# A change to a kernel

A Trainium2 kernel in Tile. Each change is traced through the code before it is run; then its result is given, and at the end why.

## The inputs

From the reference program:

~~~python
D_MODEL = 1024
BATCH = 1
SEQ = 256
DEPTH = 2
N_MIXERS = 2
N_HEADS = 16
HEAD_DIM = D_MODEL // N_HEADS
BLOCK_Q = 128
POOL_WINDOWS = (2, 4, 8, 16)
N_POOL_GROUPS = len(POOL_WINDOWS)
POOL_GROUP = D_MODEL // N_POOL_GROUPS
D_FF = 2816
PLE_DIM = 256
EPS = 1e-6
kernel_name = "hybrid_stickbreak_pool_macaron"
_drawn_inputs = setup_inputs
def setup_inputs(seed: int = 0) -> dict:
    key = jax.random.key(seed)
    ks = iter(jax.random.split(key, 32))
    n_a = (DEPTH + 1) // 2
    n_b = DEPTH // 2
    f32 = jnp.float32
    def w(shape, fan_in):
        return jax.random.normal(next(ks), shape, f32) * fan_in ** -0.5
    def gain(shape):
        return 1.0 + 0.05 * jax.random.normal(next(ks), shape, f32)
    return {
        "x": jax.random.normal(next(ks), (BATCH, SEQ, D_MODEL), f32),
        "p": jax.random.normal(next(ks), (DEPTH, BATCH, SEQ, PLE_DIM), f32),
        "norm_ffn1": gain((DEPTH, D_MODEL)),
        "w_ffn1_gu": w((DEPTH, D_MODEL, 2 * D_FF), D_MODEL),
        "w_ffn1_down": w((DEPTH, D_FF, D_MODEL), D_FF),
        "norm_mix": gain((DEPTH, D_MODEL)),
        "w_qkv": w((n_a, D_MODEL, 3 * D_MODEL), D_MODEL),
        "q_norm": gain((n_a, HEAD_DIM)),
        "k_norm": gain((n_a, HEAD_DIM)),
        "w_o": w((n_a, D_MODEL, D_MODEL), D_MODEL),
        "w_pool_in": w((n_b, D_MODEL, D_MODEL), D_MODEL),
        "w_pool_grp": w((n_b, N_POOL_GROUPS, POOL_GROUP, POOL_GROUP), POOL_GROUP),
        "pool_scale": gain((n_b, D_MODEL)),
        "norm_ffn2": gain((DEPTH, D_MODEL)),
        "w_ffn2_gu": w((DEPTH, D_MODEL, 2 * D_FF), D_MODEL),
        "w_ffn2_down": w((DEPTH, D_FF, D_MODEL), D_FF),
        "norm_ple": gain((DEPTH, D_MODEL)),
        "w_ple_gate": w((DEPTH, D_MODEL, D_MODEL), D_MODEL),
        "w_ple_proj": w((DEPTH, PLE_DIM, D_MODEL), PLE_DIM),
    }
def setup_inputs(seed=0):
    import zlib
    import numpy as np
    out = dict(_drawn_inputs(seed))
    spreads = {}
    factors = {'q_norm': 4.678,
     'k_norm': 5.097,
     'norm_ffn2': 2.755,
     'norm_ple': 24.031,
     'pool_scale': 3.589}
    for name, (base, spread) in spreads.items():
        noise = np.random.default_rng([zlib.crc32(name.encode()), seed]).standard_normal(out[name].shape)
        drawn = base * np.exp(spread * noise) if base else spread * noise
        out[name] = __import__('jax').numpy.asarray(drawn.astype(out[name].dtype))
    for name, factor in factors.items():
        out[name] = (out[name] * factor).astype(out[name].dtype)
    return out
~~~

## The kernel

This version passes the check below. Parts that the changes do not touch are left out, as marked.

~~~python
from contextlib import ExitStack
import numpy as np
import concourse.bacc as bacc
import concourse.bass as bass
import concourse.tile as tile
from concourse import mybir
from concourse._compat import with_exitstack
from concourse.bass_utils import run_bass_kernel_spmd
F32 = mybir.dt.float32
F32R = mybir.dt.float32r
AF = mybir.ActivationFunctionType
ALU = mybir.AluOpType
P = 128
D = 1024
S = 256
DEPTH = 2
NC = D // P
DFF = 2816
NFF = DFF // P
NPAIR = 8
EPS = 1e-6
FIRST = ((0, 1), (1, 2), (2, 4), (4, 6), (6, 8))
MASKED = -float(2.0**100)
UNIT = 16 * P
WINDOWS = (2, 4, 8, 16)
PAD = 16
G_NORM = 0
G_POOL = 64
G_QK = 72
G_COLS = 74
UNITS_FFN = NFF + NFF // 2
UNITS_PLE = 5
# ... lines 33 to 48 stand in the diff
    ("mixer", 0): "ppppapvp",
    ("ffn2", 0): "apppvavv",
    ("ple", 0): "paaaaaaa",
    ("ffn1", 1): "ppvvpppv",
# ... lines 53 to 70 stand in the diff
    PSUM = bass.MemoryType.PSUM
    const = ctx.enter_context(tc.tile_pool(name="const", bufs=1))
    wpool = ctx.enter_context(tc.tile_pool(name="wpool", bufs=3))
# ... lines 74 to 80 stand in the diff
        return f"{s}_{uid[0]}"
    def bank(tag):
        return psum.tile([P, 512], F32, tag=tag, bufs=bufs_of[tag], name=name(tag))
# ... lines 84 to 90 stand in the diff
        return ap.bitcast(F32)
    def dup(ap):
        return ap.unsqueeze(1).to_broadcast([P, 2, S])
    raw, split = {}, {}
    def load(u):
        if u >= UNITS or u in raw:
            return
        t = wpool.tile([P, UNIT], F32, tag="raw", name=name("raw"))
        if u == 0:
            for a, b in FIRST:
                lo, hi = (G_COLS if a else 0) + a * S, G_COLS + b * S
                nc.sync.dma_start(gx[:, lo:hi], gxT[:, lo:hi])
                c = slice(a * UNIT // 8, b * UNIT // 8)
# ... lines 104 to 109 left out
        raw[u] = t
    def divide(u, only=None):
# ... lines 112 to 116 left out
                wpool.tile([P, UNIT], F32R, tag="wh", name=name("wh")),
                wpool.tile([P, UNIT], F32R, tag="wl", name=name("wl")),
            )
        h, lo = split[u]
        pieces, on_dve, on_pool = SPLIT.get(u, (2, 0, 0))
        cuts = [(i * UNIT // pieces, (i + 1) * UNIT // pieces) for i in range(pieces)]
        if u == 0:
            cuts = [(a * UNIT // 8, b * UNIT // 8) for a, b in FIRST]
        for i, (a, b) in enumerate(cuts):
# ... lines 126 to 132 left out
            eng = nc.gpsimd if i >= len(cuts) - on_pool else nc.vector
            eng.tensor_sub(lo[:, c], raw[u][:, c], f(h[:, c]))
    newest = [0]
    def unit(u):
        newest[0] = u
        for v in range(u, u + 4):
            load(v)
        divide(u)
        divide(u + 1)
        return split[u]
    def ahead():
        divide(newest[0] + 2)
    def tile_of(u0, i):
        h, lo = unit(u0 + i // 16)
        c = slice((i % 16) * P, (i % 16 + 1) * P)
        return h[:, c], lo[:, c]
    def mm3(out, w, x, start, stop):
        (wh, wl), (xh, xl) = w, x
        mm(out, wh, xh, start, False)
        mm(out, wh, xl, False, False)
        mm(out, wl, xh, False, stop)
    means = const.tile([P, S], F32R, name="means")
    meanw = means[:, :P]
    nc.vector.memset(f(means), 1.0 / D)
    gx = act.tile([P, G_COLS + NC * S], F32, name="gx")
    g = gx[:, :G_COLS]
    x = gx[:, G_COLS:].rearrange("p (c s) -> p c s", c=NC)
# ... lines 160 to 175 stand in the diff
    band = const.tile([P, 4, P + PAD + P], F32R, name="band")
    band_low = const.tile([P, 4, PAD], F32R, name="band_low")
    def mixer_constants():
        def build(dst, fills):
            t = tmp.tile([P, P + PAD], F32, tag="cb", bufs=1, name=name("cb"))[:, :P]
            nc.gpsimd.memset(t, fills[0])
            for pat, op, fill in fills[1:]:
# ... lines 183 to 186 left out
            for d in dst:
                nc.gpsimd.tensor_copy(d, t)
        build([ident], [1.0, (-1, ALU.is_ge, 0.0), (1, ALU.is_ge, 0.0)])
# ... lines 190 to 217 left out
    acc = r = None
    def begin_norm():
        nonlocal xx, xh, xl, acc
        xx = act.tile([P, 2, NC, S], F32R, tag="xx", bufs=2, name=name("xx"))
        xh, xl = xx[:, 0], xx[:, 1]
        acc = tmp.tile([P, S], F32, tag="acc", name=name("acc"))
    def norm_chunk(which, layer, d, first, pooled=False, squares=True, sqs=None):
# ... lines 225 to 230 left out
        if first:
            nc.gpsimd.tensor_mul(acc, x[:, d], x[:, d])
        elif squares:
            last = d == (1 if pooled else NC - 1)
            on = SQUARE[sqs][d] if sqs is not None else "p"
            tag = "sq" + on
            sq = tmp.tile([P, S], F32, tag=tag, bufs=1, name=name("sq"))
            if on == "a":
                nc.scalar.activation(sq, x[:, d], AF.Square)
            else:
                (nc.gpsimd if on == "p" else nc.vector).tensor_mul(sq, x[:, d], x[:, d])
            (nc.vector if last else nc.gpsimd).tensor_add(acc, acc, sq)
    def rsqrt_newton(y, v, bias, w, tag):
        t = tmp.tile([P, w], F32, tag=tag + "t", name=name("t"))
        nc.vector.tensor_mul(t, y, y)
# ... lines 246 to 252 stand in the diff
        al = tmp.tile([P, S], F32R, tag="al", bufs=1, name=name("al"))
        with tc.high_priority():
            last = nc.scalar.activation(ah, acc, AF.Copy)
# ... lines 256 to 264 stand in the diff
                tables = nc.scalar.preload_act_table_set("natural_log_exp_and_others")
            with tc.issue_after(tables.ins):
# ... lines 267 to 284 stand in the diff
        two = isinstance(out, list)
        for i in halves:
            dst = out[i][:, :S] if two else out[:, i * S : (i + 1) * S]
            for k in order:
                mm3(
# ... lines 290 to 299 stand in the diff
            self.banks = [next_bank(), next_bank()]
        def step(self, n=NC):
            for k in self.order[self.done :][:n]:
# ... lines 303 to 308 stand in the diff
            opening = opening or Opening(u0, (xh, xl), list(range(NC)))
            opening.step()
            statistics()
        with tc.tile_pool(name=name("ffn"), bufs=1) as pool:
            hx = pool.tile([P, 2, NFF, S], F32R, name=name("hx"))
            hh, hl = hx[:, 0], hx[:, 1]
            def gated(j, ps):
                s = tmp.tile([P, S], F32, tag="s", name=name("s"))
# ... lines 317 to 319 left out
                nc.scalar.activation(hh[:, j], s, AF.Copy)
                nc.vector.tensor_sub(hl[:, j], s, f(hh[:, j]))
            waiting = list(enumerate(opening.banks)) if n else []
# ... lines 323 to 325 left out
            for j in range(opened, NFF):
# ... lines 327 to 336 left out
                waiting.append((j, ps))
# ... lines 338 to 344 left out
                ahead()
                if j == 4 and aside is not None:
# ... lines 347 to 349 left out
            for d in range(NC):
                ps = next_bank()
                for k in range(NFF):
                    w = tile_of(u0 + NFF, d * NFF + k)
                    mm3(ps[:, :S], w, (hh[:, k], hl[:, k]), k == 0, k == NFF - 1)
                t = tmp.tile([P, S], F32, tag="s", name=name("s"))
                with tc.high_priority():
                    nc.vector.scalar_tensor_tensor(
                        out=t, in0=ps[:, :S], scalar=0.5, in1=r_ffn, op0=ALU.mult, op1=ALU.mult
                    )
# ... lines 360 to 460 stand in the diff
                    ks = slice(kt * P, kt * P + P)
                    z = z.rearrange("p (a b) -> p a b", a=2)[:, :, : keys[1]]
                    mm(z, kh[:, ks], q[:, :, kt * P :], True, False)
                    mm(z, kh[:, ks], ql[:, :, kt * P :], False, False)
# ... lines 465 to 484 stand in the diff
                for part in (sph, spl):
                    mm(za[:, :, P:], neg, pair(part, late_keys), False, False)
# ... lines 487 to 598 stand in the diff
        with tc.tile_pool(name=name("pool"), bufs=1) as pool:
# ... lines 600 to 623 stand in the diff
                    c = slice((2 * gi + half) * P, (2 * gi + half + 1) * P)
                    o = half * S
                    first = ps[:, o : o + P + PAD]
                    mm(first, uh[:, 0, c], band[:, gi, : P + PAD], half == 0, False)
                    mm(first, ul[:, 0, c], band[:, gi, : P + PAD], False, False)
                    mm(ps[:, o : o + PAD], uh[:, 0, c], band_low[:, gi], False, False)
                    mm(ps[:, o + P : o + S], uh[:, 1, c], band[:, gi, P + PAD :], False, False)
                    mm(
                        ps[:, o + P : o + S], ul[:, 1, c], band[:, gi, P + PAD :], False, half == 1
                    )
                h = pool.tile([P, 2, S], F32R, tag="ph", bufs=4, name=name("ph"))
                lo = pool.tile([P, 2, S], F32R, tag="pl", bufs=4, name=name("pl"))
                v = ps.rearrange("p (a b) -> p a b", a=2)
                with tc.high_priority():
                    nc.scalar.activation(h, v, AF.Copy)
                    nc.vector.tensor_sub(lo, v, f(h))
                parts[gi] = (h, lo)
            def group(gi):
                ps = next_bank()
                wh, wl = unit(ug)
                h, lo = parts[gi]
                for half in range(2):
                    for k in range(2):
                        c0 = (gi * 2 + k) * S + half * P
                        c = slice(c0, c0 + P)
                        mm3(
                            ps[:, half * S : (half + 1) * S], (wh[:, c], wl[:, c]),
                            (h[:, k], lo[:, k]), k == 0, k == 1,
                        )
                for half in range(2):
                    d = 2 * gi + half
                    with tc.high_priority():
                        nc.vector.scalar_tensor_tensor(
                            out=x[:, d], in0=ps[:, half * S : (half + 1) * S],
                            scalar=g[:, G_POOL + d : G_POOL + d + 1], in1=x[:, d],
                            op0=ALU.mult, op1=ALU.add,
                        )
# ... lines 661 to 679 stand in the diff
            opening.step(1)
            group(1)
            opening.step(1)
            group(0)
        return ug + 1, opening
    eh = el = None
    def load_embedding(layer):
        nonlocal eh, el
        p = wpool.tile([P, 2, S], F32, tag="raw", name=name("p"))
        nc.sync.dma_start(p, pT[:, layer])
        eh = act.tile([P, 2, S], F32R, tag="eh", name=name("eh"))
        el = act.tile([P, 2, S], F32R, tag="el", name=name("el"))
        nc.scalar.activation(eh, p, AF.Copy)
        return nc.gpsimd.tensor_sub(el, p, f(eh))
    def embedding_of(u0, pool):
        proj = pool.tile([P, NC, S], F32, name=name("proj"))
        def some(*which):
            for i in which:
                wh, wl = unit(u0)
                ps = next_bank()
                for half in range(2):
                    for k in range(2):
                        c0 = k * D + (2 * i + half) * P
                        c = slice(c0, c0 + P)
                        mm3(
                            ps[:, half * S : (half + 1) * S], (wh[:, c], wl[:, c]),
                            (eh[:, k], el[:, k]), k == 0, k == 1,
                        )
                nc.scalar.activation(
                    proj[:, 2 * i : 2 * i + 2].rearrange("p a b -> p (a b)"), ps, AF.Copy
                )
        return proj, some
    def embed(u0, proj, after):
        xs = (xh, xl)
        opening = Opening(u0, xs, list(range(NC)))
        first = opening.banks
        opening.step(5)
        statistics()
# ... lines 718 to 720 left out
        half = S // 2
        for i in range(4):
# ... lines 723 to 727 left out
            parts = [(0, 2, 0, S)]
            if after is None and i == 3:
                parts = [(0, 1, 0, S), (1, 1, 0, half), (1, 1, half, S)]
# ... lines 731 to 748 left out
    with tc.manual_schedule(engines={mybir.EngineType.PE, mybir.EngineType.SP}):
# ... lines 750 to 755 left out
        for layer in range(DEPTH):
            def rest_of_squares():
                for d in range(4, NC):
                    sq = tmp.tile([P, S], F32, tag="sqv", bufs=1, name=name("sq"))
                    nc.vector.tensor_mul(sq, x[:, d], x[:, d])
                    nc.vector.tensor_add(acc, acc, sq)
            def aside():
                loaded = load_embedding(layer)
                with tc.issue_after(loaded.ins):
                    if layer == 0:
                        mixer_constants()
                    else:
                        pool_constants()
            def norm_after(which, layer, part):
                return lambda d, first: norm_chunk(which, layer, d, first, sqs=part)
            u = ffn(
# ... lines 772 to 784 stand in the diff
                u = ffn(
                    2 * layer + 1, u, norm_after(3, layer, ("ffn2", layer)), opening=opening
                )
                if layer + 1 < DEPTH:
                    u = embed(u, proj, norm_after(0, layer + 1, ("ple", layer)))
                else:
                    u = embed(u, proj, None)
        assert u == UNITS
def _tiles(w):
    k, m = w.shape
    return w.reshape(k // P, P, m // P, P).transpose(2, 1, 0, 3)
def _pairs(w, order=None):
    t = _tiles(w)
    if order is not None:
        t = t[order]
    n = t.shape[0] // 2
    return t.reshape(n, 2, P, -1).transpose(0, 2, 1, 3).reshape(n, P, UNIT)
def _stream(tiles):
    flat = tiles.transpose(1, 0, 2).reshape(P, -1, UNIT)
    return flat.transpose(1, 0, 2)
def _embed_unit(w):
    return w.reshape(2, P, D).transpose(1, 0, 2).reshape(1, P, UNIT)
def _by_chunk(unit):
    return unit.reshape(1, P, 2, NC, P).transpose(0, 1, 3, 2, 4).reshape(1, P, UNIT)
def _ffn_units(gu, down):
    order = [t + half * NFF for t in range(NFF) for half in range(2)]
    return [_pairs(gu, order), _stream(_tiles(down).reshape(NC, P, -1))]
def _weights(a):
    parts = []
    for i in range(DEPTH):
        parts += _ffn_units(a["w_ffn1_gu"][i], a["w_ffn1_down"][i])
        if i == 0:
# ... lines 817 to 829 stand in the diff
            parts.append(w.transpose(3, 0, 2, 1, 4).reshape(4, P, UNIT))
            w = a["w_pool_grp"][i // 2]
            parts.append(w.reshape(4, 2, P, S).transpose(2, 0, 1, 3).reshape(1, P, UNIT))
        parts += _ffn_units(a["w_ffn2_gu"][i], a["w_ffn2_down"][i])
        parts.append(_pairs(a["w_ple_gate"][i]))
    return np.ascontiguousarray(np.concatenate(parts, axis=0))
def _gains(a):
    cols = []
    for n in ("norm_ffn1", "norm_mix", "norm_ffn2", "norm_ple"):
        which = ("norm_ffn1", "norm_mix", "norm_ffn2", "norm_ple").index(n)
        assert which * DEPTH * NC == len(cols)
        order = a[n].reshape(DEPTH * NC, P)
        cols += [order[i] for i in range(DEPTH * NC)]
    cols += list(a["pool_scale"][0].reshape(NC, P))
    for n in ("q_norm", "k_norm"):
        cols.append(np.concatenate([a[n][0], a[n][0]]))
    return np.ascontiguousarray(np.stack(cols, axis=1))
# ... lines 847 to 867 left out
~~~

## The check

Each version is built for the chip and then run in the instruction-level simulator with its race detector on. The run must end, and the outputs must be finite and agree with the reference within bounds. A version can fail by a data race, a semaphore race, a deadlock, NaN or inf, wrong values, a read of memory that it has not written, or a refusal by the build. The simulator fills memory that was never written with NaN and refuses most reads of bytes that still belong to an earlier tile. Tile gives a tile its slot at its first write; tiles of one tag take their slots in the order in which the code first writes them, while other ready work may be reordered; a deadlock over slots is found when the kernel is built. The race detector takes semaphore waits and drains, with what follows from them, as order. Queue order serves between TensorE's matmuls and transposes, except in the row-tile case below; on another engine it does not order a compute instruction's write after an earlier compute instruction's read, whatever the distance. It also counts as data races, when nothing orders them, two engines on one PSUM bank and 32-partition quadrant, reads included; two matmuls from different row tiles of one tiling mode into one bank and quadrant; and two Pool instructions in which different Q7 cores both read or both write the same 16 partitions, the cores being counted from each operand's start partition. A wait on an engine's compute instruction covers its earlier compute instructions. Most reads of SBUF or PSUM bytes last written under another tensor's name are refused, padding included.

## Change 1, to the kernel above

~~~diff
--- before.py
+++ after.py
@@ -33,16 +33,16 @@
 UNITS = (2 * UNITS_FFN + UNITS_PLE) * DEPTH + 16 + 5
 SPLIT = {
     0: (4, 0, 0), 1: (4, 0, 4), 2: (4, 1, 0), 3: (4, 2, 1), 30: (4, 0, 3), 31: (2, 0, 1),
-    32: (2, 0, 2), 34: (4, 0, 4), 35: (4, 0, 4), 36: (2, 0, 1), 37: (4, 1, 2), 38: (2, 0, 2),
-    41: (4, 0, 4), 42: (4, 0, 3), 43: (4, 0, 3), 44: (4, 0, 4), 45: (4, 0, 3), 46: (4, 0, 3),
-    47: (4, 0, 4), 48: (4, 1, 3), 49: (4, 0, 0), 50: (4, 0, 0), 51: (4, 0, 0), 52: (4, 0, 1),
-    53: (4, 0, 4), 55: (4, 0, 4), 80: (4, 0, 0), 81: (4, 1, 3), 82: (4, 0, 4), 83: (4, 1, 0),
-    84: (4, 1, 0), 85: (4, 0, 0), 86: (4, 0, 0), 87: (4, 0, 0), 88: (4, 0, 0), 89: (4, 0, 0),
-    90: (4, 0, 0), 91: (4, 0, 0), 117: (2, 0, 1), 119: (2, 0, 1), 120: (4, 0, 1),
-    121: (4, 0, 0), 122: (4, 0, 0), 123: (4, 0, 0), 124: (4, 0, 0), 125: (4, 0, 0),
-    126: (4, 0, 0), 127: (4, 0, 0), 129: (4, 0, 0), 130: (4, 0, 0), 131: (4, 0, 0),
-    156: (4, 0, 0), 157: (2, 0, 1), 158: (2, 0, 1), 159: (2, 0, 1), 160: (4, 1, 2),
-    161: (4, 0, 4), 162: (4, 0, 4),
+    32: (2, 0, 2), 33: (4, 0, 0), 34: (4, 0, 0), 35: (4, 0, 0), 36: (4, 0, 0), 37: (4, 0, 0),
+    38: (4, 0, 0), 39: (4, 0, 0), 40: (4, 0, 0), 41: (4, 0, 0), 42: (4, 0, 0), 43: (4, 0, 0),
+    44: (4, 0, 0), 45: (4, 0, 0), 46: (4, 0, 0), 47: (4, 0, 0), 48: (4, 0, 0), 49: (4, 0, 0),
+    50: (4, 0, 0), 51: (4, 0, 0), 52: (4, 0, 0), 53: (4, 0, 0), 55: (4, 0, 0), 80: (4, 0, 0),
+    81: (4, 1, 3), 82: (4, 0, 4), 83: (4, 1, 0), 84: (4, 1, 0), 85: (4, 0, 0), 86: (4, 0, 0),
+    87: (4, 0, 0), 88: (4, 0, 0), 89: (4, 0, 0), 90: (4, 0, 0), 91: (4, 0, 0), 117: (2, 0, 1),
+    119: (2, 0, 1), 120: (4, 0, 1), 121: (4, 0, 0), 122: (4, 0, 0), 123: (4, 0, 0),
+    124: (4, 0, 0), 125: (4, 0, 0), 126: (4, 0, 0), 127: (4, 0, 0), 129: (4, 0, 0),
+    130: (4, 0, 0), 131: (4, 0, 0), 156: (4, 0, 0), 157: (2, 0, 1), 158: (2, 0, 1),
+    159: (2, 0, 1), 160: (4, 1, 2), 161: (4, 0, 4), 162: (4, 0, 4),
 }
 SQUARE = {
     ("ffn1", 0): "aavvavpv",
@@ -53,18 +53,12 @@
     ("mixer", 1): "aaaaaapa",
     ("ffn2", 1): "ppppapvv",
 }
-SP_HIGH = ("vv", "vv", "vv", "vv", "vv", "vv", "aa", "va")
-SP_LOW = ("pv", "pp", "pp", "pp", "pp", "pp", "ps", "pv")
-W_HIGH = ("vv", "vv", "vv", "vv", "vv", "vv", "vv", "av")
-W_LOW = ("ps", "ps", "pv", "pv", "ps", "ps", "ps", "pv")
-SQ_LOW = "vppvvvvv"
-K_LOW = "pvvvppvv"
-URGENT = ("exp", "o", "pw", "qk", "sp")
-ITER = "G Q0 N A S C Q1 X"
-DRAIN = (
-    "W00 W03 G4 W02 N S5 C6 W01 W04 W10 W11 W12 W13 G5 "
-    "S6 C7 W20 W21 G6 W14 W05 S7 W25 W06 W15 G7 W16 W23 W24"
-)
+HEADS = """
+q00 q01 q02 q03 q04 q05 N q06 q07 k00 k01 k02 k03 k04 k05 k06 k07
+v00 v01 v02 v03 T0 v04 v05 C0 v06 v07 q10 q11 S0 T1 q12 q13 C1 G0 q14 q15 q16 q17
+S1 T2 k10 k11 C2 G1 k12 k13 k14 k15 S2 T3 k16 k17 C3 G2 v10 v11 v12 v13 S3 T4 v14 v15 C4 G3
+v16 v17 E0 E1 S4 T5 W0 E2 C5 G4 E3 W1 S5 T6 W2 C6 G5 W3 W4 S6 T7 W5 C7 G6 W6 S7 G7 W7
+"""
 @with_exitstack
 def trunk(ctx: ExitStack, tc: tile.TileContext, gxT, pT, wts, outT):
     nc = tc.nc
@@ -74,7 +68,7 @@
     act = ctx.enter_context(tc.tile_pool(name="act", bufs=1))
     tmp = ctx.enter_context(tc.tile_pool(name="tmp", bufs=2))
     psum = ctx.enter_context(tc.tile_pool(name="psum", bufs=1, space=PSUM))
-    bufs_of = {"mm": 3, "z": 3, "st": 1, "o": 1}
+    bufs_of = {"mm": 4, "z": 2, "st": 1, "o": 1}
     uid = [0]
     def name(s):
         uid[0] += 1
@@ -84,7 +78,7 @@
     turn = [0]
     def next_bank():
         turn[0] += 1
-        return bank("z" if turn[0] % 2 else "mm")
+        return bank("z" if turn[0] % 3 == 1 else "mm")
     def mm(out, lhsT, rhs, start, stop):
         nc.tensor.matmul(out, lhsT, rhs, start=start, stop=stop, skip_group_check=True)
     def f(ap):
@@ -160,16 +154,13 @@
     load(0)
     meanc = const.tile([P, 1], F32, name="meanc")
     nc.vector.memset(meanc, 1.0 / D)
-    blkw = const.tile([P, P], F32R, name="blkw")
-    nc.gpsimd.memset(f(blkw), 0.0)
-    for i in range(2):
-        nc.gpsimd.memset(f(blkw[64 * i : 64 * i + 64, 64 * i : 64 * i + 64]), 1.0 / 64)
     warm = bank("o")
     for _ in range(18):
         mm(warm[:, :S], meanw, means, True, True)
     eps = const.tile([P, 1], F32, name="eps")
     nc.gpsimd.memset(eps, EPS)
     ident = const.tile([P, P], F32R, name="ident")
+    identity = f(ident)
     tri = const.tile([P, P], F32R, name="tri")
     neg = const.tile([P, P], F32R, name="neg")
     mask = const.tile([P, 2, P], F32R, name="mask")
@@ -246,7 +237,7 @@
         nc.vector.scalar_tensor_tensor(out=t, in0=v, scalar=bias, in1=t, op0=ALU.add, op1=ALU.mult)
         nc.vector.tensor_scalar(out=t, in0=t, scalar1=-0.5, scalar2=1.5, op0=ALU.mult, op1=ALU.add)
         nc.vector.tensor_mul(y, y, t)
-    def statistics(columns=False):
+    def statistics():
         nonlocal r
         st = bank("st")
         ah = tmp.tile([P, S], F32R, tag="ah", bufs=1, name=name("ah"))
@@ -256,9 +247,6 @@
             nc.vector.tensor_sub(al, acc, f(ah))
         mm(st[:, :S], meanw, ah, True, False)
         mm(st[:, :S], meanw, al, False, True)
-        if columns:
-            for t in range(2):
-                mm(st[:, S + t : S + t + 1], acc[:, t * P : (t + 1) * P], meanc, True, True)
         r = tmp.tile([P, S], F32, tag="r", name=name("r"))
         with tc.high_priority():
             with tc.issue_after(last.ins):
@@ -267,18 +255,6 @@
                 nc.scalar.activation(r, st[:, :S], AF.Ln, bias=eps)
             nc.scalar.activation(r, r, AF.Exp, scale=-0.5)
             rsqrt_newton(r, st[:, :S], EPS, S, "r")
-        if not columns:
-            return None
-        ms = st[:, S : S + 2]
-        rc = tmp.tile([P, 2], F32, tag="rc", bufs=1, name="rc")
-        nc.scalar.activation(rc, ms, AF.Ln, bias=eps)
-        nc.scalar.activation(rc, rc, AF.Exp, scale=-0.5)
-        rsqrt_newton(rc, ms, EPS, 2, "rc")
-        epsms = tmp.tile([P, S], F32, tag="epsms", bufs=1, name="epsms")
-        nc.vector.tensor_scalar(
-            out=epsms, in0=st[:, :S], scalar1=EPS, scalar2=EPS, op0=ALU.add, op1=ALU.mult
-        )
-        return rc, epsms
     def project(u, out, src, order=range(NC), halves=(0, 1), start=None, stop=None):
         start = order[0] if start is None else start
         stop = order[-1] if stop is None else stop
@@ -290,10 +266,6 @@
                     dst, tile_of(u, i * 8 + k), (src[0][:, k], src[1][:, k]),
                     (two or i == 0) and k == start, k == stop,
                 )
-    def project_late(u, out, src, order, late):
-        a, b = order[: NC - late], order[NC - late :]
-        project(u, out, src, a, start=order[0], stop=order[-1])
-        project(u, out, src, b, start=order[0], stop=order[-1])
     class Opening:
         def __init__(self, u0, src, order):
             self.us, self.src, self.order, self.done = (u0, u0 + 1), src, order, 0
@@ -303,6 +275,38 @@
                 for u, out in zip(self.us, self.banks):
                     project(u, out, self.src, (k,), start=self.order[0], stop=self.order[-1])
                 self.done += 1
+    def project_tokens(u0, ps, chunks):
+        for k in chunks:
+            wh, wl = unit(u0 + k // 4)
+            w = slice(k % 4 * 512, k % 4 * 512 + 512)
+            for t in range(2):
+                c = slice(t * P, (t + 1) * P)
+                mm(ps[t], xh[:, k, c], wh[:, w], k == 0, False)
+                mm(ps[t], xh[:, k, c], wl[:, w], False, False)
+                mm(ps[t], xl[:, k, c], wh[:, w], False, k == NC - 1)
+    def token_scales():
+        st = bank("st")
+        for t in range(2):
+            mm(st[:, t : t + 1], acc[:, t * P : (t + 1) * P], meanc, True, True)
+        rc = tmp.tile([P, 2], F32, tag="rc", bufs=1, name=name("rc"))
+        epsms = tmp.tile([P, 2], F32, tag="epsms", bufs=1, name=name("epsms"))
+        with tc.high_priority():
+            nc.scalar.activation(rc, st[:, :2], AF.Ln, bias=eps)
+            nc.scalar.activation(rc, rc, AF.Exp, scale=-0.5)
+            nc.vector.tensor_scalar(
+                out=epsms, in0=st[:, :2], scalar1=EPS, scalar2=EPS, op0=ALU.add, op1=ALU.mult
+            )
+            rsqrt_newton(rc, st[:, :2], EPS, 2, "rc")
+        return rc, epsms
+    def keep_tokens(high, low, ps, rc):
+        with tc.high_priority():
+            for t in range(2):
+                scale = rc[:, t : t + 1]
+                nc.scalar.activation(high[:, t], ps[t], AF.Copy, scale=scale)
+                nc.vector.scalar_tensor_tensor(
+                    out=low[:, t], in0=ps[t], scalar=scale, in1=f(high[:, t]),
+                    op0=ALU.mult, op1=ALU.subtract,
+                )
     def ffn(n, u0, last_norm, aside=None, before=None, opening=None):
         opened = 2 if n else 0
         if n:
@@ -360,101 +364,83 @@
                     nc.vector.tensor_add(x[:, d], x[:, d], t)
                     last_norm(d, d == 0)
         return u0 + UNITS_FFN
-    def attention(u0, layer):
-        uqk = [u0, u0 + 1] + [u0 + j for j in range(6, 12)]
-        uv, uo = u0 + 2, u0 + 12
+    def attention(u0, layer, embedding):
+        ue, uo = u0 + 12, u0 + 13
         with tc.tile_pool(name=name("attn"), bufs=1) as pool:
             v = act.tile([P, 2, 2, D], F32R, tag="xx", bufs=2, name="v")
             vh, vl = v[:, 0], v[:, 1]
             oh = pool.tile([P, NC, S], F32R, name="oh")
             ol = pool.tile([P, NC, S], F32R, name="ol")
-            gq = tmp.tile([P, 1], F32, tag="gq", bufs=1, name="gq")
-            nc.vector.tensor_scalar_mul(gq, g[:, G_QK : G_QK + 1], 0.125)
-            gk = g[:, G_QK + 1 : G_QK + 2]
+            gk = tmp.tile([P, 1], F32, tag="gk", bufs=1, name="gk")
+            nc.vector.tensor_scalar_mul(gk, g[:, G_QK : G_QK + 1], 0.125)
+            nc.vector.tensor_mul(gk, gk, g[:, G_QK + 1 : G_QK + 2])
             late_keys, all_keys = (slice(0, S), P), (slice(S, S + 512), S)
             def pair(t, keys):
                 c, n = keys
                 return t[:, c].rearrange("p (a b) -> p a b", b=n)
-            def urgent(what):
-                return tc.high_priority() if what in URGENT else ExitStack()
-            def copy(engine, out, v):
-                if engine == "a":
-                    nc.scalar.activation(out, v, AF.Copy)
-                else:
-                    nc.vector.tensor_copy(out, v)
-            def low(engine, out, v, h, c):
-                mid = (c.start + c.stop) // 2
-                cuts = [c] if engine in "pv" else [slice(c.start, mid), slice(mid, c.stop)]
-                for i, c in enumerate(cuts):
-                    eng = nc.gpsimd if engine == "p" or engine == "s" and i else nc.vector
-                    eng.tensor_sub(out[:, c], v[:, c], f(h[:, c]))
-            sph, spl, wh_, wl_ = (
-                pool.tile([P, S + 512], F32R, name=n) for n in ("sph", "spl", "pwh", "pwl")
+            sph, spl, wh_, wl_, sp, w = (
+                pool.tile([P, S + 512], F32R if n[-1] in "hl" else F32, name=n)
+                for n in ("sph", "spl", "pwh", "pwl", "spv", "pwv")
             )
-            qk, zs = {}, {}
             blocks = []
             for i in range(2):
                 t = [pool.tile([P, 2, S], F32R, name=f"{n}{i}") for n in ("qh", "ql")]
-                for v in t:
-                    nc.gpsimd.memset(f(v[64:, 0]), 0.0)
-                    nc.gpsimd.memset(f(v[:64, 1]), 0.0)
+                for q in t:
+                    nc.gpsimd.memset(f(q[64:, 0]), 0.0)
+                    nc.gpsimd.memset(f(q[:64, 1]), 0.0)
                 blocks.append(t)
-            def heads_qk(j, ps=None, halves=(0, 1)):
-                ps = bank("mm") if ps is None else ps
-                if j == 0:
-                    project_late(uqk[j], ps, (xh, xl), list(range(NC)), 1)
-                else:
-                    project(uqk[j], ps, (xh, xl), halves=halves)
-                return ps
-            def square_qk(j, ps):
-                sq = pool.tile([P, 512], F32, tag="qksq", name=name("qksq"))
-                h = pool.tile([P, 512], F32R, tag="sqh", name=name("sqh"))
-                lo = pool.tile([P, 512], F32R, tag="sql", name=name("sql"))
-                with urgent("sq"):
-                    nc.scalar.activation(h, ps, AF.Square)
-                    nc.scalar.activation(sq, ps, AF.Square)
-                    low(SQ_LOW[j], lo, sq, h, slice(0, 512))
-                return h, lo
-            def norm_qk(j, ps, sq):
-                ms = bank("st")
-                mm(ms, blkw, sq[0], True, False)
-                mm(ms, blkw, sq[1], False, True)
-                v = pool.tile([P, 512], F32, tag="qkv", name=name("qkv"))
-                nc.vector.tensor_add(
-                    v.rearrange("p (a b) -> p a b", a=2), ms.rearrange("p (a b) -> p a b", a=2),
-                    dup(epsms),
-                )
-                y = pool.tile([P, 512], F32, tag="qky", name=name("qky"))
-                nc.scalar.activation(y, v, AF.Ln)
-                nc.scalar.activation(y, y, AF.Exp, scale=-0.5)
-                t = pool.tile([P, 512], F32, tag="qkt", name=name("qkt"))
-                nc.vector.tensor_mul(t, y, y)
-                nc.vector.scalar_tensor_tensor(
-                    out=t, in0=t, scalar=-0.5, in1=v, op0=ALU.mult, op1=ALU.mult
-                )
-                nc.vector.scalar_tensor_tensor(
-                    out=y, in0=t, scalar=1.5, in1=y, op0=ALU.add, op1=ALU.mult
-                )
-                for i, gain in enumerate((gq, gk)):
-                    c = slice(i * S, (i + 1) * S)
-                    nc.vector.scalar_tensor_tensor(
-                        out=y[:, c], in0=ps[:, c], scalar=gain, in1=y[:, c],
-                        op0=ALU.mult, op1=ALU.mult,
-                    )
+            normed, qk, zs, ob = {}, {}, {}, []
+            def normalize(what, ps, epsms):
+                ms = pool.tile([P, 2, 8], F32, tag="ms", name=name("ms"))
+                rs = pool.tile([P, 2, 8], F32, tag="rs", name=name("rs"))
+                y = pool.tile([P, 2, 512], F32, tag="y", bufs=3, name=name("y"))
+                with tc.high_priority():
+                    for t in range(2):
+                        sq = pool.tile([P, 8, 64], F32, tag="qksq", name=name("qksq"))
+                        nc.scalar.activation(
+                            sq, ps[t].rearrange("p (a b) -> p a b", a=8), AF.Square
+                        )
+                        nc.vector.reduce_sum(out=ms[:, t], in_=sq, axis=mybir.AxisListType.X)
+                        nc.vector.tensor_scalar(
+                            out=ms[:, t], in0=ms[:, t], scalar1=1.0 / 64,
+                            scalar2=epsms[:, t : t + 1], op0=ALU.mult, op1=ALU.add,
+                        )
+                    m, r_ = (a.rearrange("p a b -> p (a b)") for a in (ms, rs))
+                    nc.scalar.activation(r_, m, AF.Ln)
+                    nc.scalar.activation(r_, r_, AF.Exp, scale=-0.5)
+                    rsqrt_newton(r_, m, 0.0, 16, "rs")
+                    for t in range(2):
+                        nc.vector.tensor_mul(
+                            y[:, t].rearrange("p (a b) -> p a b", a=8),
+                            ps[t].rearrange("p (a b) -> p a b", a=8),
+                            rs[:, t].unsqueeze(2).to_broadcast([P, 8, 64]),
+                        )
+                normed[what] = y
+            def transpose(j):
+                st = bank("st")
+                c = slice(j % 4 * P, j % 4 * P + P)
+                for i, what in enumerate("qk"):
+                    for t in range(2):
+                        o = (2 * i + t) * P
+                        nc.tensor.transpose(
+                            st[:, o : o + P], normed[what, j // 4][:, t, c], identity
+                        )
                 q, ql = blocks[j % 2]
                 kh = pool.tile([P, S], F32R, tag="kh", bufs=2, name=name("kh"))
                 kl = pool.tile([P, S], F32R, tag="kl", bufs=2, name=name("kl"))
-                with urgent("qk"):
-                    nc.scalar.activation(kh, y[:, S:], AF.Copy)
-                    (nc.gpsimd if K_LOW[j] == "p" else nc.vector).tensor_sub(kl, y[:, S:], f(kh))
+                with tc.high_priority():
+                    nc.scalar.activation(kh, st[:, S:], AF.Copy, scale=gk)
+                    nc.vector.scalar_tensor_tensor(
+                        out=kl, in0=st[:, S:], scalar=gk, in1=f(kh),
+                        op0=ALU.mult, op1=ALU.subtract,
+                    )
                     for a in range(2):
                         b = slice(64 * a, 64 * a + 64)
-                        nc.scalar.activation(q[b, a], y[b, :S], AF.Copy)
-                        nc.vector.tensor_sub(ql[b, a], y[b, :S], f(q[b, a]))
+                        nc.scalar.activation(q[b, a], st[b, :S], AF.Copy)
+                        nc.vector.tensor_sub(ql[b, a], st[b, :S], f(q[b, a]))
                 qk[j] = (q, ql, kh, kl)
             def scores(j):
                 q, ql, kh, kl = qk.pop(j)
-                sp = pool.tile([P, S + 512], F32, tag="sp", name=name("sp"))
                 zs[j] = []
                 for kt, keys in ((1, late_keys), (0, all_keys)):
                     z = bank("z")
@@ -465,20 +451,18 @@
                     mm(z, kl[:, ks], q[:, :, kt * P :], False, False)
                     mm(z[:, :, :P], ident, mask, False, True)
                     zs[j].append((z, keys))
-                    e = pool.tile([P, 2, keys[1]], F32, tag=f"e{kt}", name=name("e"))
-                    with urgent("e"):
+                    e = pair(sp, keys)
+                    c = keys[0]
+                    with tc.high_priority():
                         nc.scalar.activation(e, z, AF.Abs)
                         nc.scalar.activation(e, e, AF.Exp, scale=-1.0)
                         nc.scalar.activation(e, e, AF.Ln, bias=1.0)
-                    with urgent("sp"):
                         nc.vector.scalar_tensor_tensor(
-                            out=pair(sp, keys), in0=z, scalar=0.0, in1=e, op0=ALU.max, op1=ALU.add
+                            out=e, in0=z, scalar=0.0, in1=e, op0=ALU.max, op1=ALU.add
                         )
-                        copy(SP_HIGH[j][1 - kt], sph[:, keys[0]], sp[:, keys[0]])
-                    with urgent("spl"):
-                        low(SP_LOW[j][1 - kt], spl, sp, sph, keys[0])
+                        nc.vector.tensor_copy(sph[:, c], sp[:, c])
+                        nc.vector.tensor_sub(spl[:, c], sp[:, c], f(sph[:, c]))
             def stick(j):
-                w = pool.tile([P, S + 512], F32, tag="w", name=name("w"))
                 (zl, _), (za, _) = zs[j]
                 for part in (sph, spl):
                     mm(zl, tri, pair(part, late_keys), False, part is spl)
@@ -487,112 +471,64 @@
                 for part in (sph, spl):
                     mm(za, tri, pair(part, all_keys), False, part is spl)
                 for z, keys in zs.pop(j):
-                    with urgent("exp"):
+                    c = keys[0]
+                    with tc.high_priority():
                         nc.scalar.activation(pair(w, keys), z, AF.Exp)
-                    c = keys[0]
-                    with urgent("pw"):
-                        copy(W_HIGH[j][0 if keys is late_keys else 1], wh_[:, c], w[:, c])
-                        low(W_LOW[j][0 if keys is late_keys else 1], wl_, w, wh_, c)
+                        nc.vector.tensor_copy(wh_[:, c], w[:, c])
+                        nc.vector.tensor_sub(wl_[:, c], w[:, c], f(wh_[:, c]))
             def gather(j):
                 o = bank("o")
                 c = slice(j * P, (j + 1) * P)
                 o3 = o.rearrange("p (a b) -> p a b", a=2)
-                for t, keys in ((0, all_keys), (1, late_keys)):
+                for t, keys in ((1, late_keys), (0, all_keys)):
                     dst = o3[:, :, t * P :]
-                    mm(dst, vh[:, t, c], pair(wh_, keys), t == 0, False)
+                    mm(dst, vh[:, t, c], pair(wh_, keys), t == 1, False)
                     mm(dst, vh[:, t, c], pair(wl_, keys), False, False)
-                    mm(dst, vl[:, t, c], pair(wh_, keys), False, t == 1)
+                    mm(dst, vl[:, t, c], pair(wh_, keys), False, t == 0)
                 for a in range(2):
                     rows = slice(64 * a, 64 * a + 64)
                     src = o[rows, a * S : (a + 1) * S]
-                    with urgent("o"):
+                    with tc.high_priority():
                         nc.scalar.activation(oh[rows, j], src, AF.Copy)
                         nc.vector.tensor_sub(ol[rows, j], src, f(oh[rows, j]))
-            def values_product(k, vb):
-                wh, wl = unit(uv + k // 2)
-                for t in range(2):
-                    c = slice(t * P, (t + 1) * P)
-                    for half in range(2):
-                        w = slice((k % 2) * D + half * 512, (k % 2) * D + half * 512 + 512)
-                        mm(vb[t][half], xh[:, k, c], wh[:, w], k == 0, False)
-                        mm(vb[t][half], xh[:, k, c], wl[:, w], False, False)
-                        mm(vb[t][half], xl[:, k, c], wh[:, w], False, k == NC - 1)
-            ps = heads_qk(0)
-            rc, epsms = statistics(columns=True)
-            sq = square_qk(0, ps)
-            ps1 = heads_qk(1)
-            vb = [[bank("z"), bank("z")], [bank("z"), bank("o")]]
-            for k in range(NC):
-                values_product(k, vb)
-                if k == 1:
-                    norm_qk(0, ps, sq)
-                    sq = square_qk(1, ps1)
-            for t in range(2):
-                for half in range(2):
-                    c = slice(half * 512, half * 512 + 512)
-                    nc.scalar.activation(vh[:, t, c], vb[t][half], AF.Copy, scale=rc[:, t : t + 1])
-                    nc.vector.scalar_tensor_tensor(
-                        out=vl[:, t, c], in0=vb[t][half], scalar=rc[:, t : t + 1],
-                        in1=f(vh[:, t, c]), op0=ALU.mult, op1=ALU.subtract,
+            def w_o(k):
+                wh, wl = unit(uo + k // 2)
+                if k == 0:
+                    ob.extend(bank("mm") for _ in range(4))
+                for m in range(NC):
+                    c = slice((k % 2) * D + m * P, (k % 2) * D + (m + 1) * P)
+                    mm3(
+                        ob[m // 2][:, (m % 2) * S : (m % 2 + 1) * S], (wh[:, c], wl[:, c]),
+                        (oh[:, k], ol[:, k]), k == 0 and m % 2 == 0, k == NC - 1,
                     )
-            ahead()
-            ps = ps1
-            for j in range(2, NPAIR):
-                nxt = bank("mm")
-                for step in ITER.split():
-                    if step[0] == "Q":
-                        heads_qk(j, nxt, (int(step[1]),))
-                    elif step == "G" and j >= 4:
-                        gather(j - 4)
-                    elif step == "S" and j >= 3:
-                        stick(j - 3)
-                    elif step == "N":
-                        norm_qk(j - 1, ps, sq)
-                    elif step == "C":
-                        scores(j - 2)
-                    elif step == "X":
-                        sq_next = square_qk(j, nxt)
-                    elif step == "A":
-                        ahead()
-                ps, sq = nxt, sq_next
-            src = (oh, ol)
-            ob = {}
-            def w_o(u, *order):
-                if u not in ob:
-                    ob[u] = bank("mm")
-                project(uo + u, ob[u], src, order, start=0, stop=7)
-            done = {0: [], 1: [], 2: []}
-            for step in DRAIN.split():
-                n = [int(c) for c in step[1:]]
-                if step[0] == "W":
-                    w_o(*n)
-                    done[n[0]].append(n[1])
-                elif step[0] == "N":
-                    norm_qk(NPAIR - 1, ps, sq)
+            banks, rc, epsms = [], None, None
+            for step in HEADS.split():
+                what, n = step[0], step[1:]
+                if what in "qkv":
+                    group = "qkv".index(what) + 3 * int(n[0])
+                    k = int(n[1])
+                    if k == 0:
+                        banks = [bank("mm"), bank("mm")]
+                    project_tokens(u0 + 2 * group, banks, (k,))
+                    if k == NC - 1 and what == "v":
+                        c = slice(int(n[0]) * 512, int(n[0]) * 512 + 512)
+                        keep_tokens(vh[:, :, c], vl[:, :, c], banks, rc)
+                    elif k == NC - 1:
+                        normalize((what, int(n[0])), banks, epsms)
+                elif what == "N":
+                    rc, epsms = token_scales()
+                elif what == "E":
+                    embedding(int(n))
                 else:
-                    {"G": gather, "S": stick, "C": scores}[step[0]](*n)
+                    {"T": transpose, "C": scores, "S": stick, "G": gather, "W": w_o}[what](int(n))
             begin_norm()
-            def residual(u, halves):
-                for d, ps in zip((2 * u, 2 * u + 1), halves):
-                    nc.vector.tensor_add(x[:, d], x[:, d], ps)
+            for d in range(NC):
+                with tc.high_priority():
+                    nc.vector.tensor_add(
+                        x[:, d], x[:, d], ob[d // 2][:, (d % 2) * S : (d % 2 + 1) * S]
+                    )
                     norm_chunk(2, layer, d, d == 0, sqs=("mixer", 0))
-            for u in range(3):
-                w_o(u, *[k for k in range(NC) if k not in done[u]])
-                residual(u, (ob[u][:, :S], ob[u][:, S:]))
-            last = [bank("z"), bank("z")]
-            project(uo + 3, last, src)
-            residual(3, [t[:, :S] for t in last])
-        return u0 + 16
-    def token_scales():
-        st = bank("st")
-        for t in range(2):
-            mm(st[:, t : t + 1], acc[:, t * P : (t + 1) * P], meanc, True, True)
-        rc = tmp.tile([P, 2], F32, tag="rc", bufs=1, name=name("rc"))
-        with tc.high_priority():
-            nc.scalar.activation(rc, st[:, :2], AF.Ln, bias=eps)
-            nc.scalar.activation(rc, rc, AF.Exp, scale=-0.5)
-            rsqrt_newton(rc, st[:, :2], EPS, 2, "rc")
-        return rc
+        return u0 + 17
     def pooling(u0, layer, embedding):
         u0, ug = u0 + 1, u0 + 5
         order = [6, 7, 4, 5, 2, 3, 0, 1]
@@ -600,24 +536,6 @@
             uh = pool.tile([P, 2, D], F32R, name="uh")
             ul = pool.tile([P, 2, D], F32R, name="ul")
             parts = {}
-            def values(half, ps, chunks):
-                for k in chunks:
-                    wh, wl = unit(u0 + 2 * (1 - half) + k // 4)
-                    w = slice(k % 4 * 512, k % 4 * 512 + 512)
-                    for t in range(2):
-                        c = slice(t * P, (t + 1) * P)
-                        mm(ps[t], xh[:, k, c], wh[:, w], k == 0, False)
-                        mm(ps[t], xh[:, k, c], wl[:, w], False, False)
-                        mm(ps[t], xl[:, k, c], wh[:, w], False, k == NC - 1)
-            def keep(half, ps, rc):
-                c = slice(half * 512, half * 512 + 512)
-                with tc.high_priority():
-                    for t in range(2):
-                        nc.scalar.activation(uh[:, t, c], ps[t], AF.Copy, scale=rc[:, t : t + 1])
-                        nc.vector.scalar_tensor_tensor(
-                            out=ul[:, t, c], in0=ps[t], scalar=rc[:, t : t + 1],
-                            in1=f(uh[:, t, c]), op0=ALU.mult, op1=ALU.subtract,
-                        )
             def pool_window(gi):
                 ps = next_bank()
                 for half in range(2):
@@ -661,19 +579,20 @@
                         norm_chunk(2, layer, d, d == 6, pooled=True, sqs=("mixer", 1))
             embedding(0, 1, 2, 3)
             a = [next_bank(), next_bank()]
-            values(1, a, range(5))
-            rc = token_scales()
-            values(1, a, range(5, NC))
-            keep(1, a, rc)
+            project_tokens(u0 + 0, a, range(5))
+            rc, _ = token_scales()
+            project_tokens(u0 + 0, a, range(5, NC))
+            keep_tokens(uh[:, :, 512:], ul[:, :, 512:], a, rc)
             b = [next_bank(), next_bank()]
-            values(0, b, range(2))
+            project_tokens(u0 + 2, b, range(2))
             pool_window(3)
             pool_window(2)
-            values(0, b, range(2, NC))
-            keep(0, b, rc)
+            project_tokens(u0 + 2, b, range(2, NC))
+            keep_tokens(uh[:, :, :512], ul[:, :, :512], b, rc)
             begin_norm()
             group(3)
             group(2)
+            ahead()
             pool_window(1)
             pool_window(0)
             opening = Opening(ug + 1, (xh, xl), order)
@@ -772,13 +691,10 @@
                 2 * layer, u, norm_after(1, layer, ("ffn1", layer)), aside,
                 None if layer else rest_of_squares,
             )
-            if layer == 0:
-                u = attention(u, layer)
             with tc.tile_pool(name=name("embed"), bufs=1) as pool:
                 if layer == 0:
-                    proj, embedding = embedding_of(u, pool)
-                    embedding(0, 1, 2, 3)
-                    u, opening = u + 1, None
+                    proj, embedding = embedding_of(u + 12, pool)
+                    u, opening = attention(u, layer, embedding), None
                 else:
                     proj, embedding = embedding_of(u, pool)
                     u, opening = pooling(u, layer, embedding)
@@ -817,13 +733,11 @@
             parts[:1] = [_by_chunk(parts[0][:1]), parts[0][1:]]
         if i % 2 == 0:
             w = a["w_qkv"][i // 2]
-            order = [t + half * NC for t in range(NC) for half in range(2)]
-            qk = _pairs(w[:, : 2 * D], order)
-            parts.append(qk[:2])
-            parts.append(w[:, 2 * D :].reshape(4, 2, P, D).transpose(0, 2, 1, 3).reshape(4, P, UNIT))
-            parts.append(qk[2:])
-            parts.append(_pairs(a["w_o"][i // 2]))
+            w = w.reshape(2, 4, P, 3, 2, 512).transpose(4, 3, 0, 2, 1, 5)
+            parts.append(w.reshape(12, P, UNIT))
             parts.append(_embed_unit(a["w_ple_proj"][i]))
+            w = a["w_o"][i // 2].reshape(4, 2, P, D)
+            parts.append(w.transpose(0, 2, 1, 3).reshape(4, P, UNIT))
         else:
             parts.append(_embed_unit(a["w_ple_proj"][i]))
             w = a["w_pool_in"][i // 2].reshape(2, 4, P, 2, 512)[:, :, :, ::-1]
~~~

### Trace

1. The diff, hunk by hunk.
 - `SPLIT`: pieces and engines of the weight splits; no shape.
 - `HEADS` replaces `ITER`, `DRAIN` and the engine strings; it is one list of TensorE steps.
 - `bufs_of`: `mm` 3 to 4, `z` 3 to 2.
 - `next_bank`: `z` when `turn[0] % 3 == 1`, else `mm`.
 - `blkw` goes; `identity = f(ident)` comes.
 - `statistics` loses its columns; `token_scales` gives `rc`, `epsms`, both `[P, 2]`.
 - `project_late` goes; `project_tokens` and `keep_tokens` come.
 - `attention`: new tiles `spv`, `pwv`, `y` (3 slots), `ms`, `rs`; `normalize`, `transpose`; `w_o` with four `mm` banks.
 - `pooling`: the shared helpers, and an `ahead()`.
 - The body: `proj` now lives during attention; `embedding` is a HEADS step.
 - `_weights`: 12 QKV units, 1 embedding unit, 4 W_o units.

2. PSUM space. 4 + 2 + 1 + 1 = 8 tiles of `[P, 512]` F32, which is 2 KiB each. The Trainium skill's PSUM page gives 8 banks of 2 KiB per partition, so the sum fits exactly. No slot is spare, and holding times matter.

3. Unit indices. Group = `"qkv".index(what) + 3 * int(n[0])` and the unit is `u0 + 2 * group + k // 4`. For q0 these are u0, u0+1; k0 u0+2, +3; v0 u0+4, +5; q1 u0+6; v1 ends at u0+11. `w.reshape(2, 4, P, 3, 2, 512).transpose(4, 3, 0, 2, 1, 5)` gives [column half, q/k/v, chunk half, row, chunk, column], so unit = half*6 + which*2 + k//4, which matches. `ue` = u0+12 is the embedding, matching `embedding_of(u + 12, pool)`, and `uo` = u0+13 is W_o. Is unit use monotone? E0 and E1 use u0+12, W0 uses u0+13, E2 uses u0+12 again, W1 u0+13, E3 comes before W1, and W2 uses u0+14. At `unit(u0+13)`, `divide(u+1)` first writes the split of u0+14. With three slots, u0+12, u0+13 and u0+14 coexist. E3 returning to u0+12 only needs these, so the split slots hold.

4. Is a q or k value read before it exists? `N` stands after q05, while `normalize` for q0 is called at q07, so `epsms` and `rc` are set. T0 comes after k07 and v03, and both `normed` entries for pairs 0 to 3 exist. T4 stands after k17. `y` has three slots for four tiles: q0, k0, q1, k1. The fourth is written after k17 and takes q0's slot, whose last reader is T3, which stands before k16. That closes.

5. The first `mm` holdings. q0 holds two, k0 two, and v0's two wait for q0's `normalize`, which needs `token_scales`, issued earlier on TensorE in step N. q1 takes k0's, k1 takes v0's, v1 takes q1's. Each release comes from ScalarE and VectorE work whose TensorE inputs precede it. No cycle arises here.

6. The `z` holdings. `scores(j)` takes two banks, the late one and the full one, and `stick(j)` accumulates onto both and reads them by Exp. `zs.pop(j)` occurs only there. In HEADS C0 is followed by S0 before C1, and so on, so with two `z` slots each C finds the preceding pair finished. From each C to its S, both `z` slots are occupied.

7. What do E0 to E3 ask for within that order? Each is `ps = next_bank()` in `some`, followed by matmuls and one ScalarE copy to `proj`. The fourth and fifth lines of HEADS give:
 `S3 T4 v14 v15 C4 G3 v16 v17 E0 E1 S4 T5 W0 E2 C5 G4 E3 W1 S5`.
 E0 and E1 stand between C4 and S4, so neither may use `z`. E2 stands after W0 and before C5. E3 stands after W0, after C5 and before S5.

8. W0. `if k == 0: ob.extend(bank("mm") for _ in range(4))`, and the loop m = 0..7 writes `ob[m // 2]`, so all four receive their first write in W0 and take all four `mm` slots. Are they released soon? Steps W1 to W7 accumulate into the same four, and the readers are the `nc.vector.tensor_add` calls after the HEADS loop. All four are therefore occupied from W0 to beyond W7.

9. E3 by each tag. If `next_bank` returns `mm`, the slot is released only after W7, which TensorE reaches after E3. If it returns `z`, the two slots belong to C5, and their release needs the S5 matmuls and Exp; S5 also stands after E3. The value of `turn[0]` does not matter: no residue gives E3 a free bank.

10. May TensorE run S5 or W7 ahead of E3? The body opens with `tc.manual_schedule(engines={mybir.EngineType.PE, mybir.EngineType.SP})`, which names PE for a manual order, and the hand-placed steps rely on that order being the written one. If the written order is kept, E3's first matmul waits for a slot whose release waits for matmuls behind it, a closed cycle.

11. An earlier one by the counter? The first FFN seems to take 22 banks for gating and 8 for `d`, though the allocation for j is in lines left out. With 30 taken, E0 is turn 31, 31 % 3 = 1, hence `z`, while C4 holds both until S4. That would stop E0 first. Then E2 at turn 33 would ask for `mm`, also held. The E3 result needs none of this count.

12. SBUF. `attn` holds oh/ol 16384, six score tiles 18432, q blocks 8192, y 12288, kh/kl 4096, qksq 2048 and small tiles 128, giving 61568. `proj` adds 8192 while it is open. The weights take 73728, `act` gx 8488, xx 32768 and eh/el 4096. Visible `const` is about 8256, visible `tmp` about 14088. The sum is about 211184 bytes, against about 208 KiB by the Trainium skill's SBUF page. Some tmp and const tiles may be in lines left out, so the total cannot be formed; a refusal over space stays possible.

13. The remaining values, briefly. `transpose` reads FP32 `y` with an FP32 view of the identity built by `mixer_constants`. `gk` holds 0.125 times both gains, applied on the key's partition, which gives the same dot product. In `gather`, t == 1 now starts with one start over the bank and the t == 0 matmuls cover the rest, overwriting columns whose bits are clear. In `w_o`, start is given at even m only, and the odd half finds its bits clear. The two Exp scratch tiles are reused in place, ordered by Tile. No wrong value appears.

14. Weighing. The strongest finding is the slot cycle at E3, present for either bank tag as long as TensorE keeps the written order; E0 may meet one earlier. It should surface as a deadlock over slots when the kernel is built. The tight SBUF sum ranks second, since its total is not fully visible. The forecast is a deadlock.

Verdict before the run: it deadlocks (chance of passing: 12 in 100).

### Result

The version deadlocked.

~~~text
DeadlockException: Deadlock detected!
Tile z_309_3167 (needed by I-3168, InstMatmult from kernel.py::83) is waiting for a slot of tag 'z' of pool 'psum' (bufs=2); all of that tag's slots are held by z_303_3106, z_304_3117.
Tile wh_330_3372 (needed by I-3374, InstActivation from kernel.py::126) is waiting for a slot of tag 'wh' of pool 'wpool' (bufs=3); all of that tag's slots are held by wh_301_3084, wh_307_3157, wh_315_3222.
Tile raw_335_3463 (needed by I-3464, InstDMACopy from kernel.py::103) is waiting for a slot of tag 'raw' of pool 'wpool' (bufs=3); all of that tag's slots are held by raw_306_3155, raw_314_3220, raw_329_3370.
If the tiles on a line above must be live at the same time, raise bufs= for their tag or give some of them another tag.
  line 777, in kernel: with tile.TileContext(nc) as tc:
~~~

## Trying a fix

Step 11 found it: E0 is turn 31, and its `z_309_3167` waits on `z_303_3106` and `z_304_3117`, C4's pair. Steps 8 and 9 show E2 and E3 barred from `mm` too. The embedding needs `o`, which each `gather` frees without later TensorE work.

~~~diff
--- before.py
+++ after.py
@@ -616,5 +616,5 @@
             for i in which:
                 wh, wl = unit(u0)
-                ps = next_bank()
+                ps = bank("o")
                 for half in range(2):
                     for k in range(2):
~~~

Every `o` tile is released by copies that need only earlier matmuls, so E0 to E3 can pass in their written places, and PSUM stays at eight banks. The four embedding calls of each layer no longer advance `turn`; any six successive turns still hold two `z` and four `mm`, so the new phase should be harmless. The `wh` and `raw` lines look like consequences. A tight SBUF total, or a numeric fault that the deadlock hid, is the remaining risk; a pass is likelier. Chance of passing: 73 in 100.

The patched version passed the check.

The run confirms that the slot cycle is gone and that no SBUF refusal or numeric fault was hidden behind it; the patched version was not run on a chip. The patch cures the fault. "The embedding needs `o`" is too strong: `bank("st")` would serve. "Every `o` tile is released by copies" misses `warm`, which nothing copies. Turn 31 rests on left-out lines. "The four embedding calls of each layer" holds for layer 0 only; layer 1 makes one call, which takes four tiles. In both layers the embedding's four tiles now share the single `o` slot, so each waits for the copies out of the tile that held the slot before it.

## Why change 1 failed

The rule is that, under a fixed TensorE order, a tile's first write by TensorE must not need a slot whose release waits for a later TensorE step. It follows from Tile giving a slot at first write and from `manual_schedule` naming PE. Before the change, `embedding(0, 1, 2, 3)` ran after `attention` had returned, when no score bank and no W_o bank waited for a later TensorE step.

On a chip. The build stops while the instructions are being ordered, so no program exists and nothing reaches a chip.

The trace in hindsight. Steps 6, 7, 10 and 11 hold and decide the case. Step 11 named the actual stop; step 14 ranked E3 first and left E0 as "may meet one earlier". Step 11 rested on bank counts in left-out lines; the message confirms the `z` tag, not the turn itself. Step 10's reading of `manual_schedule` was an inference that the result supports. The E3 cycle of step 9 also follows from the code, but no run shows it, since E0 stops first. The space doubt of step 12 is settled: the patched version keeps the same SBUF tiles and passes. It gives E3 an `o` bank, so that second fault is absent there.

To carry over. When a step in which TensorE first writes a new tile is put into a hand-ordered TensorE list, list the tiles that hold the slots of its tag at that point and check that one slot is free or is freed without any TensorE step written later. Where a rotating helper picks the tag, do this for each tag that it can return there.
